# A change to a kernel

A Trainium2 kernel in Tile. Each change is traced through the code before it is run; then its result is given, and at the end why.

## The inputs

From the reference program:

~~~python
D_MODEL = 1024
BATCH = 1
SEQ = 1024
DEPTH = 1
EPS = 1e-6
N_BRANCH = 3
BRANCH_WIDTH = D_MODEL // 2
GLA_HEADS = 4
GLA_DV = BRANCH_WIDTH // GLA_HEADS
GLA_DK = GLA_DV // 2
GLA_RANK = 16
GLA_TAU = 16.0
GLA_CHUNK = 16
GLA_QK = GLA_HEADS * GLA_DK
GLA_V = GLA_HEADS * GLA_DV
SC_WIDTH = BRANCH_WIDTH
CONV_K = 3
DIL_PATTERNS = ((128, 1), (512, 4), (2048, 16))
DIL_GROUPS = len(DIL_PATTERNS)
DIL_HEADS = 4
DIL_HD = BRANCH_WIDTH // DIL_HEADS
DIL_W = DIL_GROUPS * DIL_HEADS * DIL_HD
DIL_BLOCK = 128
ROPE_THETA = 10000.0
D_FF = 2816
IN_SIZES = (GLA_QK, GLA_QK, GLA_V, GLA_V, GLA_RANK,
            SC_WIDTH, SC_WIDTH, SC_WIDTH,
            DIL_W, DIL_W, DIL_W)
IN_COLS = sum(IN_SIZES)
kernel_name = "hybrid_gated_gla_shortconv_dilated_attn"
_drawn_inputs = setup_inputs
def setup_inputs(seed: int = 0) -> dict:
    key = jax.random.key(seed)
    ks = jax.random.split(key, 24)
    f32 = jnp.float32
    def nrm(k, shape, scale):
        return jax.random.normal(k, shape, f32) * scale
    def gain(k, shape):
        return 1.0 + 0.02 * jax.random.normal(k, shape, f32)
    x = jax.random.normal(ks[0], (BATCH, SEQ, D_MODEL), f32)
    offset = jax.random.randint(ks[1], (BATCH, 1), 0, 4096, dtype=jnp.int32)
    positions = (offset + jnp.arange(SEQ, dtype=jnp.int32)[None, :]).astype(jnp.int32)
    return {
        "x": x,
        "positions": positions,
        "w_in": nrm(ks[2], (DEPTH, D_MODEL, IN_COLS), D_MODEL ** -0.5),
        "w_alpha_up": nrm(ks[3], (DEPTH, GLA_RANK, GLA_QK), GLA_RANK ** -0.5),
        "b_alpha": nrm(ks[4], (DEPTH, GLA_QK), 0.1),
        "gla_norm_g": gain(ks[5], (DEPTH, GLA_DV)),
        "sc_conv_w": nrm(ks[6], (DEPTH, CONV_K, SC_WIDTH), CONV_K ** -0.5),
        "w_gate": nrm(ks[7], (DEPTH, D_MODEL, N_BRANCH * D_MODEL), D_MODEL ** -0.5),
        "b_gate": nrm(ks[8], (DEPTH, N_BRANCH * D_MODEL), 0.02),
        "w_branch": nrm(ks[9], (DEPTH, N_BRANCH, BRANCH_WIDTH, D_MODEL), BRANCH_WIDTH ** -0.5),
        "w_mix_out": nrm(ks[10], (DEPTH, D_MODEL, D_MODEL), D_MODEL ** -0.5),
        "pre_mix_g": gain(ks[11], (DEPTH, D_MODEL)),
        "post_mix_g": gain(ks[12], (DEPTH, D_MODEL)),
        "pre_ffn_g": gain(ks[13], (DEPTH, D_MODEL)),
        "post_ffn_g": gain(ks[14], (DEPTH, D_MODEL)),
        "w_ff_gate": nrm(ks[15], (DEPTH, D_MODEL, D_FF), D_MODEL ** -0.5),
        "w_ff_up": nrm(ks[16], (DEPTH, D_MODEL, D_FF), D_MODEL ** -0.5),
        "ff_conv_w": nrm(ks[17], (DEPTH, CONV_K, D_FF), CONV_K ** -0.5),
        "ff_conv_b": nrm(ks[18], (DEPTH, D_FF), 0.02),
        "w_ff_down": nrm(ks[19], (DEPTH, D_FF, D_MODEL), D_FF ** -0.5),
    }
def setup_inputs(seed=0):
    import zlib
    import numpy as np
    out = dict(_drawn_inputs(seed))
    spreads = {}
    factors = {'b_alpha': 3.052,
     'gla_norm_g': 5.73,
     'b_gate': 8.0,
     'post_mix_g': 3.507,
     'pre_ffn_g': 3.299,
     'post_ffn_g': 4.964,
     'ff_conv_b': 4.892}
    for name, (base, spread) in spreads.items():
        noise = np.random.default_rng([zlib.crc32(name.encode()), seed]).standard_normal(out[name].shape)
        drawn = base * np.exp(spread * noise) if base else spread * noise
        out[name] = __import__('jax').numpy.asarray(drawn.astype(out[name].dtype))
    for name, factor in factors.items():
        out[name] = (out[name] * factor).astype(out[name].dtype)
    return out
~~~

## The kernel

This version passes the check below. Parts that the changes do not touch are left out, as marked.

~~~python
import math
from contextlib import ExitStack, nullcontext
import numpy as np
import concourse.bass as bass
from concourse import mybir
from concourse._compat import with_exitstack
F32 = mybir.dt.float32
F32R = mybir.dt.float32r
I32 = mybir.dt.int32
U8 = mybir.dt.uint8
AF = mybir.ActivationFunctionType
OP = mybir.AluOpType
T = 1024
D = 1024
FF = 2816
EPS = 1e-6
HD = 128
SCALE = HD ** -0.5
THETA = 10000.0
IN_COLS = 7696
COL_GQ, COL_GK, COL_GV, COL_GO, COL_A = 0, 256, 512, 1024, 1536
COL_SB, COL_SC, COL_SX = 1552, 2064, 2576
COL_DQ, COL_DK, COL_DV = 3088, 4624, 6160
NEG = -1.0e30
K_ID, K_MA, K_M2, K_INV = 0, 128, 384, 512
K_ALL = 513
M_ID, M_LV = 0, 128
M_ALL = 128 + 7 * 64
C_BG, C_SW, C_FW, C_FB, C_BA = 0, 24, 36, 102, 124
C_ALL = 126
# ... lines 31 to 48 left out
def two_pi_parts():
    parts, rest = [], 2.0 * math.pi
    for _ in range(5):
        e = math.floor(math.log2(rest))
        q = 2.0 ** (e - 5)
        v = math.floor(rest / q) * q
        parts.append(v)
        rest -= v
    parts.append(rest)
    return parts
@with_exitstack
def trunk(ctx: ExitStack, tc, x, positions, w_in, w_alpha_up, b_alpha, gla_norm_g, sc_conv_w,
# ... lines 61 to 63 left out
    V, S, G, PE = nc.vector, nc.scalar, nc.gpsimd, nc.tensor
    main = ctx.enter_context(tc.tile_pool(name="main", bufs=1))
    rawp = ctx.enter_context(tc.tile_pool(name="raw", bufs=3))
    wp = ctx.enter_context(tc.tile_pool(name="wp", bufs=2))
    sm = ctx.enter_context(tc.tile_pool(name="sm", bufs=2))
    psum = ctx.enter_context(tc.tile_pool(name="psum", bufs=1, space=bass.MemoryType.PSUM))
    dram = ctx.enter_context(tc.tile_pool(name="dram", bufs=1, space=bass.MemoryType.DRAM))
    def pt(tag, name):
        return psum.tile([128, 512], F32, name=name, tag=tag,
                         bufs={"g": 4, "s": 2, "t": 1, "o": 1}[tag])
    def slot(tag, shape, dt=F32, name=None):
        return main.tile(shape, dt, name=name or tag, tag=tag)
    d_sig = dram.tile([3 * D, T], F32, name="d_sig")
    d_ysc = dram.tile([512, T], F32, name="d_ysc")
    d_qk = dram.tile([2, 1536, T], F32, name="d_qk")
    d_gqk = dram.tile([512, T], F32, name="d_gqk")
    d_go = dram.tile([8, 128, 512], F32, name="d_go")
    d_v = dram.tile([3, T, 512], F32, name="d_v")
    d_x1 = dram.tile([T, D], F32, name="d_x1")
    d_act = dram.tile([FF, T], F32, name="d_act")
    d_st = [dram.tile([48, 128], F32, name=f"d_st{i}") for i in range(4)]
    d_c = [dram.tile([3, T], F32, name=f"d_c{i}") for i in range(4)]
    cst = main.tile([128, K_ALL], F32, name="cst")
# ... lines 87 to 90 left out
    mk = main.tile([128, M_ALL], U8, name="mk")
    identm = mk[:, :128]
    def row_bcast(dst, src, n, off=0):
        nc.sync.dma_start(dst, bass.AP(tensor=src.tensor, offset=src.offset + off, ap=[[0, 128], [1, n]]))
# ... lines 95 to 103 left out
    eps = main.tile([128, 1], F32, name="eps")
    V.memset(eps, EPS)
    S.activation(sm.tile([128, 1], F32, name="rq"), eps, AF.Sqrt)
    def rstd(ss, n, w=1):
        if w == 2:
            s1 = sm.tile([128, 1], F32, name="rs")
            V.tensor_tensor(s1, ss[:, :1], ss[:, 1:], op=OP.add)
            ss, w = s1, 1
        q = sm.tile([128, w], F32, name="rq")
        S.activation(q, ss, AF.Sqrt, bias=eps, scale=1.0 / n)
        v = sm.tile([128, w], F32, name="rv")
        V.tensor_scalar(v, ss, 1.0 / n, EPS, op0=OP.mult, op1=OP.add)
        r0 = sm.tile([128, w], F32, name="rr")
        V.reciprocal(r0, q)
        t = sm.tile([128, w], F32, name="rt")
# ... lines 119 to 124 left out
        r = sm.tile([128, w], F32, name="ro")
        V.tensor_tensor(r, r0, t, op=OP.mult)
        return r
    def split(h, l, src, eng=V):
        S.activation(h, src, AF.Copy)
        eng.tensor_tensor(l, src, h.bitcast(F32), op=OP.subtract)
    class W:
        pass
    def wload(aps, shape):
        raws = []
        for ap in aps:
            raws.append(rawp.tile([128, shape[0] // len(aps), shape[1]], F32, name="raw", tag="raw"))
            nc.sync.dma_start(raws[-1], ap)
        return raws
    def wunit(aps, shape, pool=None, raws=None, eng=V):
        u = W()
        a, n = shape
        if pool is None:
            u.h = wp.tile([128, a, n], F32R, name="wh", tag="wh")
            u.l = wp.tile([128, a, n], F32R, name="wl", tag="wl")
        else:
            u.h, u.l = pool
        step = a // len(aps)
        for i, ap in enumerate(aps):
            raw = raws[i] if raws else wload([ap], [step, n])[0]
            split(u.h[:, i * step:(i + 1) * step], u.l[:, i * step:(i + 1) * step], raw, eng)
        return u
    def cols_of(src, c0, n=256, k=8):
        v = src.rearrange("(k p) c -> p k c", p=128)
        h = k // 2
        return [v[:, :h, c0:c0 + n], v[:, h:k, c0:c0 + n]], [k, n]
    def wcols(src, c0, n=256, k=8):
        return wunit(*cols_of(src, c0, n, k))
    def gemm_row(ps, u, c0, kw, kx, xs, st, en):
        a, b = u.h[:, kw, c0:c0 + 128], u.l[:, kw, c0:c0 + 128]
        for h in range(2):
            PE.matmul(ps[h], a, xs[h][0][:, kx, :], start=st, stop=False)
        for h in range(2):
            PE.matmul(ps[h], a, xs[h][1][:, kx, :], start=False, stop=False)
        for h in range(2):
            PE.matmul(ps[h], b, xs[h][0][:, kx, :], start=False, stop=en)
    def gemm(wl_, c0, ks, xs, name):
        ps = [pt("g", f"{name}{h}") for h in range(2)]
        wh, wl = wl_
        nk = len(ks)
        for i, (kw, kx) in enumerate(ks):
            st, en = i == 0, i == nk - 1
            a = wh[:, kw, c0:c0 + 128]
# ... lines 173 to 180 left out
    def gemm_by_part(us, xs, name, n, out, tags=(["g"] * 4,) * 2):
        nc_ = 2 * len(us)
        for h in range(2):
            ps = [pt(tags[h][c], f"{name}{h}") for c in range(nc_)]
# ... lines 185 to 195 left out
    def block_sums(B, scratch, Ts):
        f = lambda h, c, j, cs: B[h][c][:, 4 * j:4 * j + 4, cs].bitcast(F32)
        for q in range(2):
# ... lines 199 to 204 left out
            V.tensor_tensor(t1, t1, f(0, 1, 0, cs), op=OP.subtract)
            split(*out(0), t1)
            G.tensor_tensor(f12, f22, f12, op=OP.subtract)
            V.tensor_tensor(f22, f22, t1, op=OP.subtract)
            split(*out(1), f22)
            V.tensor_tensor(t4, f(0, 0, 1, cs), f22, op=OP.subtract)
            G.tensor_tensor(t4, t4, f(0, 1, 1, cs), op=OP.add)
            split(*out(2), f12)
            split(*out(3), t4)
    def seven(src, c0, B, Ts, tmp, dst, use):
        v = src.rearrange("(k p) c -> p k c", p=128)
# ... lines 216 to 219 left out
        for i in range(2):
            sets.append([wp.tile([128, 4, 4, 128], F32R, name=n, tag=n) for n in ("wh", "wl")])
        op = lambda i: (sets[i // 4][0][:, i % 4], sets[i // 4][1][:, i % 4])
        split(*op(0), A11)
        split(*op(1), A12)
        G.tensor_tensor(s1, A21, A22, op=OP.add)
        split(*op(2), s1)
        G.tensor_tensor(s2, s1, A11, op=OP.subtract)
        split(*op(3), s2)
        G.tensor_tensor(s1, A12, s2, op=OP.subtract)
        split(*op(4), s1)
        G.tensor_tensor(A21, A11, A21, op=OP.subtract)
        split(*op(5), A21)
        split(*op(6), A22)
        blk = lambda j, l: (B[l][0][:, 4 * j:4 * j + 4], B[l][1][:, 4 * j:4 * j + 4])
        tt = lambda i: (Ts[i][:, 0], Ts[i][:, 1])
        def prod(ps, a, b, first):
            for k in range(4):
                for n, (x, y) in enumerate(((0, 0), (0, 1), (1, 0))):
                    PE.matmul(ps, a[x][:, k], b[y][:, k], start=first and k == 0 and n == 0,
                              stop=k == 3 and n == 2, skip_group_check=not first)
        X, Y, Z = pt("g", "sX"), pt("s", "sY"), pt("g", "sZ")
        prod(X, op(0), blk(0, 0), True)
# ... lines 243 to 260 left out
        def rest():
            prod(X, op(6), tt(3), False)
            use(1, 0, X)
        pending.append(rest)
    pending = []
    def last_product():
        while pending:
            pending.pop(0)()
    class Ring:
        def __init__(self, aps):
            self.aps, self.n = aps, 0
        def __call__(self, *_):
            self.n += 1
            return self.aps[(self.n - 1) % len(self.aps)]
    def halves_ring(tags=("t0", "t1", "t2")):
        ts = [slot(t, [128, 2, 512], name="ring") for t in tags]
        return Ring([t[:, i] for t in ts for i in range(2)])
    H = [[main.tile([128, 8, 512], F32R, name=f"H{h}{c}", tag=f"H{h}{c}") for c in "hl"] for h in range(2)]
    def to_channels(src, t, dst):
        hh, hl = dst[t // 4]
        c0 = (t % 4) * 128
        for q in range(2):
            p = pt("s", "tr")
            for k in range(4):
                PE.transpose(p[:, k * 128:(k + 1) * 128], src[:, (q * 4 + k) * 128:(q * 4 + k + 1) * 128], ident)
            pv = p.rearrange("p (k t) -> p k t", k=4)
            split(hh[:, q * 4:q * 4 + 4, c0:c0 + 128], hl[:, q * 4:q * 4 + 4, c0:c0 + 128], pv)
    gpre = slot("t0", [128, T], name="gpre")
    xg = [slot("G0", [128, 4, D], name="xg0"), slot("G1", [128, 4, D], name="xg1")]
# ... lines 290 to 302 left out
    for t in range(8):
        xt = xg[t // 4][:, t % 4]
        ss = sm.tile([128, 1], F32, name="ss")
# ... lines 306 to 322 left out
    cols = main.tile([128, C_ALL], F32, name="cols")
# ... lines 324 to 326 left out
    ggl = main.tile([128, 128], F32, name="ggl")
    row_bcast(ggl, gla_norm_g, 128)
    wup = main.tile([32, 256], F32, name="wup")
# ... lines 330 to 333 left out
    TS = [slot(f"G{i}", [128, 2, 4, 512], F32R, name=f"T{i}") for i in range(4)]
    STMP = [fr[:, 3, :512], fr[:, 3, 512:]]
    def gate_out(dt):
        def use(i, l, c, to=None):
            d = dt + i
            o = to if to is not None else (ring() if (i, l) == (1, 0) else c)
            S.activation(o, c, AF.Sigmoid, bias=cols[:, C_BG + d:C_BG + d + 1])
            nc.sync.dma_start(d_sig[d * 128:(d + 1) * 128, l * 512:l * 512 + 512], o)
        return use
# ... lines 343 to 348 left out
        def use_c(i, l, c):
            if (i, l) == (1, 0):
                S.activation(cx[1][:, hs(0)], c, AF.Copy)
        def use_x(i, l, c, jp=jp):
            V.tensor_tensor(cx[i][:, hs(l)], cx[i][:, hs(l)], c, op=OP.mult)
            if (i, l) in ((0, 1), (1, 0)):
                j = 2 * jp + i
                w = [cols[:, C_SW + 4 * a + j:C_SW + 4 * a + j + 1] for a in range(3)]
                S.activation(y[i], cx[i], AF.Copy, scale=w[2])
                V.scalar_tensor_tensor(y[i][:, 1:], cx[i][:, :T - 1], w[1], y[i][:, 1:], op0=OP.mult, op1=OP.add)
                V.scalar_tensor_tensor(y[i][:, 2:], cx[i][:, :T - 2], w[0], y[i][:, 2:], op0=OP.mult, op1=OP.add)
        def use_b(i, l, c, jp=jp):
            V.tensor_tensor(y[i][:, hs(l)], y[i][:, hs(l)], c, op=OP.mult)
            r = (2 * jp + i) * 128
            nc.sync.dma_start(d_ysc[r:r + 128, hs(l)], y[i][:, hs(l)])
# ... lines 364 to 368 left out
    pos = rawp.tile([128, T], I32, name="pos", tag="raw")
# ... lines 370 to 372 left out
    MAGIC = 1.5 * 2.0 ** 23
# ... lines 374 to 377 left out
    PI = 3.14159265
# ... lines 379 to 391 left out
    DIL = (1, 4, 16)
    SW = Ring([fr[:, 2, :512], fr[:, 2, 512:]])
# ... lines 394 to 409 left out
    for ch in range(0, 1536, 256):
        for w, col in enumerate((COL_DQ, COL_DK)):
            seven(w_in2, col + ch, H, TS, STMP, ring, rope_out(w, ch))
    def gla_out(w):
        def use(i, l, c):
            o = ring() if (i, l) == (1, 0) else c
            if w == 0 or o is not c:
                S.activation(o, c, AF.Copy, scale=0.125 if w == 0 else 1.0)
            r = (2 * w + i) * 128
            nc.sync.dma_start(d_gqk[r:r + 128, l * 512:l * 512 + 512], o)
        return use
    seven(w_in2, COL_GQ, H, TS, STMP, ring, gla_out(0))
    seven(w_in2, COL_GK, H, TS, STMP, ring, gla_out(1))
    vops = Ring([wp.tile([128, 2, 4, 256], F32R, name=n, tag=n) for n in ("wh", "wl", "wh", "wl")])
    vsrc = [fr[:, i].rearrange("p (k c) -> p k c", k=4) for i in range(4)]
    vsrc = Ring(vsrc + [rawp.tile([128, 4, 256], F32, name="vsrc", tag="raw") for i in range(3)])
    vout = Ring([slot(t, [128, T], name="vout") for t in ("t0", "t1", "t2")])
    def seven_tok(g):
        v = w_in2.rearrange("(k p) c -> p k c", p=128)
        c0 = COL_DV + 512 * g
        A = {}
# ... lines 431 to 435 left out
        def op(src):
            o = vops()
            split(o[:, 0], o[:, 1], src)
            return o
        def add(o, a, b, how=OP.subtract):
            G.tensor_tensor(o, a, b, op=how)
            return o
        blk = lambda j, l: (H[l][0][:, 4 * j:4 * j + 4], H[l][1][:, 4 * j:4 * j + 4])
        tt = lambda i: (TS[i][:, 0], TS[i][:, 1])
        def prod(ps, a, b, first):
            for t in range(4):
                o = ps[t // 2][:, t % 2 * 256:t % 2 * 256 + 256]
                ts = slice(t * 128, t * 128 + 128)
                for k in range(4):
                    for n, (x, y) in enumerate(((0, 0), (1, 0), (0, 1))):
                        PE.matmul(o, b[y][:, k, ts], a[:, x, k], start=first and t % 2 == 0 and k == 0 and n == 0,
                                  stop=k == 3 and n == 2, skip_group_check=not first or t % 2 == 1)
        def copy(c, ps):
            for h in range(2):
                S.activation(c[:, h * 512:h * 512 + 512], ps[h], AF.Copy)
        def plus(c, ps):
            for h in range(2):
                V.tensor_tensor(c[:, h * 512:h * 512 + 512], c[:, h * 512:h * 512 + 512], ps[h], op=OP.add)
        def store(c, i, l):
            nc.sync.dma_start(d_v[g, l * 512:l * 512 + 512, i * 256:i * 256 + 256].rearrange("(t p) e -> p t e", p=128),
                              c.rearrange("p (t e) -> p t e", t=4))
        X = [pt("g", "vX") for h in range(2)]
# ... lines 463 to 466 left out
        Y = [pt("s", "vY") for h in range(2)]
# ... lines 468 to 470 left out
        Z = [pt("g", "vZ") for h in range(2)]
# ... lines 472 to 484 left out
        def rest():
            prod(X, o, tt(3), False)
            c21 = vout()
            copy(c21, X)
            store(c21, 1, 0)
# ... lines 490 to 494 left out
    PQ = slot("G1", [128, 4, T], name="gPQ")
    for j in range(4):
        nc.sync.dma_start(qk[:, j], d_gqk[j * 128:(j + 1) * 128])
    wa_raw = rawp.tile([128, 8, 16], F32, name="wa_raw", tag="raw")
    wa = rawp.tile([128, 8, 32], F32R, name="wa", tag="raw")
    nc.sync.dma_start(wa_raw, w_in2.rearrange("(k p) c -> p k c", p=128)[:, :, COL_A:COL_A + 16])
    split(wa[:, :, :16], wa[:, :, 16:], wa_raw)
    alow = slot("t0", [32, T], name="alow")
    ps = [pt("g", "al") for h in range(2)]
# ... lines 504 to 531 left out
    def tok_piece(u, name, tp):
        p = pt("g", name).rearrange("p (a c) -> p a c", a=2)
        for a in range(2):
            t = 2 * tp + a
            hh, hl = H[t // 4]
            cs = slice((t % 4) * 128, (t % 4) * 128 + 128)
            for k in range(8):
                PE.matmul(p[:, a], hh[:, k, cs], u.h[:, k], start=k == 0, stop=False)
                PE.matmul(p[:, a], hh[:, k, cs], u.l[:, k], start=False, stop=False)
                PE.matmul(p[:, a], hl[:, k, cs], u.h[:, k], start=False, stop=k == 7)
        return p
    def pieces():
        for n in range(2):
            u = wcols(w_in2, COL_GV + n * 256)
            for tp in (2, 3, 0, 1):
                S.activation(gv[:, 2 * tp:2 * tp + 2, n * 256:n * 256 + 256], tok_piece(u, "gvp", tp), AF.Copy)
                yield
        for n in range(2):
            u = wcols(w_in2, COL_GO + n * 256)
            for tp in (2, 3, 0, 1):
# ... lines 552 to 556 left out
                nc.sync.dma_start(d_go[n * 4 + tp], sg)
                yield
    Sb = slot("G2", [128, 8, 4, 128], name="Sb")
    G.memset(Sb, 0.0)
# ... lines 561 to 565 left out
    def gla_diag():
        for bp in range(4):
            for w in range(2):
                bs = slice(w * 64, w * 64 + 64)
                p = pt("s", "gd").rearrange("p (c i) -> p c i", i=128)
                for c in range(4):
                    ts = slice((2 * bp + c // 2) * 128, (2 * bp + c // 2) * 128 + 128)
                    PE.matmul(p[:, c], qk[bs, 2 + c % 2, ts], qk[bs, c % 2, ts], start=True, stop=True)
                V.copy_predicated(Sb[:, 2 * bp:2 * bp + 2].rearrange("p b (a w) i -> p w (b a) i", w=2)[:, w],
                                  identm[:, None, :].to_broadcast([128, 4, 128]), p)
# ... lines 576 to 609 left out
    gla_diag()
    next(more)
    for l in range(7):
        gla_level(l)
        for _ in range(2 if l else 3):
            next(more, None)
    for _ in more:
        pass
    def again(src, j, hi, lo, eng=V):
        raw = rawp.tile([128, T], F32, name="yr", tag="raw")
        nc.sync.dma_start(raw, src[j * 128:(j + 1) * 128])
        split(hi, lo, raw, eng)
    yh, yl, zh, zl = [main.tile([128, 4, T], F32R, name=f"y{t}", tag=t) for t in ("H0h", "H0l", "H1h", "H1l")]
    for j in range(4):
        again(d_ysc, j, zh[:, j], zl[:, j], G)
    b4 = slot("G4", [128, 4, T], name="dE")
    wps = Ring([wp.tile([128, 2, 4, 256], F32R, name=n, tag=n) for n in ("wh", "wl")])
    m01 = [wp.tile([128, 2, T], F32, name="m01", tag=n) for n in ("wh", "wl")]
    m01 = [t[:, i] for t in m01 for i in range(2)] + [b4[:, i] for i in range(4)]
    dec = sm.tile([128, 2, 8], F32, name="dec", bufs=1)
# ... lines 630 to 635 left out
    for bp in range(4):
        p = pt("s", "kT")
        for bb in range(2):
            for a in range(2):
                PE.transpose(p[:, bb * 256 + a * 128:bb * 256 + a * 128 + 128],
                             PQ[:, 2 + a, (2 * bp + bb) * 128:(2 * bp + bb) * 128 + 128], ident)
        S.activation(kin[:, 2 * bp:2 * bp + 2], p.rearrange("p (b c) -> p b c", c=256), AF.Copy)
    ssg = sm.tile([128, 32], F32, name="ssg", bufs=1)
# ... lines 644 to 651 left out
            if b:
                PE.matmul(p, qk[bs, h // 2, b * 128:b * 128 + 128], state[bs, h // 2], start=False, stop=True)
        if b < 7:
            p2 = pt("s", "gst")[:, :256].rearrange("p (a e) -> p a e", a=2)
            for h in range(4):
                bs = slice((h % 2) * 64, (h % 2) * 64 + 64)
                PE.matmul(p2[bs, h // 2], kin[:, b, h * 64:h * 64 + 64], gv[:, b, h * 128:h * 128 + 128],
                          start=True, stop=True)
            new = states[:, b % 2]
            for a in range(2):
                if b:
                    V.scalar_tensor_tensor(new[:, a], state[:, a], dec[:, a, b:b + 1], p2[:, a],
                                           op0=OP.mult, op1=OP.add)
                else:
                    V.tensor_copy(new[:, a], p2[:, a])
            state = new
        for h in range(4):
            S.activation(gv[:, b, h * 128:h * 128 + 128], po[h % 2][:, h // 2], AF.Square,
                         accum_out=ssg[:, 4 * b + h:4 * b + h + 1])
        for w in range(2):
            V.tensor_copy(gv[:, b].rearrange("p (a w e) -> p a w e", w=2, e=128)[:, :, w], po[w])
    rg = rstd(ssg, 128, 32)
    for n in range(2):
        for tp in range(4):
            sg = gsg()
            nc.sync.dma_start(sg, d_go[n * 4 + tp])
            y4 = gv[:, 2 * tp:2 * tp + 2, n * 256:n * 256 + 256].rearrange("p b (h e) -> p b h e", h=2)
            r4 = rg.rearrange("p (b h) -> p b h", h=4)[:, 2 * tp:2 * tp + 2, 2 * n:2 * n + 2]
            V.tensor_tensor(y4, y4, r4[:, :, :, None].to_broadcast([128, 2, 2, 128]), op=OP.mult)
            sgv = sg.rearrange("p (a c) -> p a c", a=2)
            G.tensor_tensor(sgv, sgv, gv[:, 2 * tp:2 * tp + 2, n * 256:n * 256 + 256], op=OP.mult)
            pT = pt("s", "yT")
            for h in range(2):
                for a in range(2):
                    PE.transpose(pT[:, h * 256 + a * 128:h * 256 + a * 128 + 128], sgv[:, a, h * 128:h * 128 + 128], ident)
            ts = slice(tp * 256, tp * 256 + 256)
            split(yh[:, 2 * n:2 * n + 2, ts], yl[:, 2 * n:2 * n + 2, ts], pT.rearrange("p (h t) -> p h t", h=2))
    b0 = slot("G0", [128, 4, T], name="dA")
    b1 = slot("G1", [128, 4, T], name="dB")
    b2 = slot("G2", [128, 4, T], name="dC")
    b3 = slot("G3", [128, 4, T], name="dD")
    QK = Ring([b0[:, i] for i in range(4)] + [b1[:, i] for i in range(2)])
    VB = Ring([b2[:, i] for i in range(4)])
    OT = [b3[:, i] for i in range(4)] + [b1[:, i] for i in (2, 3)]
    SP = [slot(t, [128, 2, 512], name="sp") for t in ("t0", "t2")]
    SP = Ring([t[:, i] for t in SP for i in range(2)])
    PTs = slot("t1", [128, 2, 512], name="pts")
    def own(ap, g, h=None):
        return ap if g == 0 else ap.rearrange("p (m r) -> p r m", r=DIL[g])
    ORDER = [(j, g) for j in range(4) for g in (0, 1, 2)]
    qs, ks, vs = [[None] * 12 for _ in range(3)]
    def load_qk(n, w):
        j, g = ORDER[n]
        dst = QK()
        r = (g * 4 + j) * 128
        if g == 2 and w == 0:
            for h in range(2):
                nc.sync.dma_start(dst.rearrange("p (r h m) -> p h r m", h=2, r=16)[:, h],
                                  d_qk[w, r:r + 128, h * 512:h * 512 + 512].rearrange("p (r m) -> p r m", r=16))
        else:
            nc.sync.dma_start(dst, d_qk[w, r:r + 128])
        (qs, ks)[w][n] = dst
    def load_v(n):
        j, g = ORDER[n]
        dst = VB().rearrange("p (b e) -> p b e", b=8)
        v = d_v[g][:, j * 128:j * 128 + 128]
        if g == 0:
            nc.sync.dma_start(dst, v.rearrange("(b p) e -> p b e", p=128))
        elif g == 1:
            for h in range(2):
                nc.sync.dma_start(dst[:, h::2], v[h * 512:h * 512 + 512].rearrange("(p r) e -> p r e", r=4))
        else:
            w = v.rearrange("(m b r) e -> r m b e", b=8, r=2)
            for r in range(2):
                nc.sync.dma_start(dst[r * 64:r * 64 + 64], w[r])
        vs[n] = dst
    def keys(x, g, b0, b1):
        if g == 0:
            return x[:, b0 * 128:b1 * 128]
        if g == 1:
            return x.rearrange("p (h r m) -> p r h m", h=2, r=4)[:, b0 // 2, b0 % 2:b0 % 2 + b1 - b0]
        return x.rearrange("p (h r m) -> p r h m", h=2, r=16)[:, 2 * b0:2 * b0 + 2]
    stats = [None] * 4
    steps = {}
    def place(s):
        return (s // 4, s % 4, *ORDER[s // 4])
    def scores(s):
        n, bp, j, g = place(s)
        if s % 12 == 0:
            stats[j] = sm.tile([128, 48], F32, name="st", bufs=3)
        st_ = stats[j]
        q, k = qs[n], ks[n]
        ps = pt("s", "ds").rearrange("p (b m) -> p b m", b=2)
        sb = SP().rearrange("p (b m) -> p b m", b=2)
        prev = [(b > 0 if g == 0 else b % 2 == 1) if g < 2 else False for b in (2 * bp, 2 * bp + 1)]
        for bb in range(2):
            b = 2 * bp + bb
            lo = 0 if prev[bb] else 128
            PE.matmul(ps[:, bb, lo:], q[:, b * 128:b * 128 + 128] if g == 2 else keys(q, g, b, b + 1), keys(k, g, b - 1 + lo // 128, b + 1), start=True, stop=True)
        for bb in range(2):
            b = 2 * bp + bb
            lo = 0 if prev[bb] else 128
            m = mask2 if g == 2 else maskA[:, lo:]
            cm = g * 16 + b
            V.tensor_tensor_reduce(out=sb[:, bb, lo:], in0=ps[:, bb, lo:], in1=m, scale=1.0, scalar=-3.0e38,
                                   op0=OP.add, op1=OP.max, accum_out=st_[:, cm:cm + 1])
            nm = sm.tile([128, 1], F32, name="nm", bufs=4)
            V.tensor_scalar(nm, st_[:, cm:cm + 1], -SCALE, None, op0=OP.mult)
            S.activation(sb[:, bb, lo:], sb[:, bb, lo:], AF.Exp, bias=nm, scale=SCALE,
                         accum_out=st_[:, cm + 8:cm + 9])
        steps[s] = sb, prev
    def turn(s):
        sb, prev = steps[s]
        pT = pt("to"[s % 2], "pT")
        parts = [(bb, w) for bb in range(2) for w in range(2) if w == 1 or prev[bb]]
        for i, (bb, w) in enumerate(parts):
            PE.transpose(pT[:, i * 128:i * 128 + 128], sb[:, bb, w * 128:w * 128 + 128], ident)
        S.activation(PTs[:, s % 2, :len(parts) * 128], pT[:, :len(parts) * 128], AF.Copy)
        steps[s] = parts, prev
    def values(s):
        n, bp, j, g = place(s)
        parts, prev = steps.pop(s)
        if bp % 2 == 0:
            steps["po"] = pt("g", "po")
        po = steps["po"]
        for i, (bb, w) in enumerate(parts):
            b = 2 * bp + bb
            c = (b % 4) * 128
            PE.matmul(po[:, c:c + 128], vs[n][:, b - 1 + w], PTs[:, s % 2, i * 128:i * 128 + 128],
                      start=w == 0 or not prev[bb], stop=w == 1)
        if bp % 2 == 1:
            ot = OT[j % 2 * 3 + g]
            hf = bp // 2
            if g == 0:
                S.activation(ot[:, hf * 512:hf * 512 + 512], po, AF.Copy)
            else:
                m = DIL[g] // 2
                S.activation(own(ot, g)[:, hf * m:hf * m + m], po.rearrange("p (r m) -> p r m", r=m), AF.Copy)
    def combine(j):
        st_, VT, RR, out = stats[j], places["vt"], places["rr"], places["yd"][j]
        ot = OT[j % 2 * 3:j % 2 * 3 + 3]
        pS = pt("t", "pS")
        PE.transpose(pS[:48, :128], st_, ident)
        sT = VT[:48, :128]
        V.tensor_copy(sT, pS[:48, :128])
        nc.sync.dma_start(d_st[j], sT)
        R = RR[:, :768].rearrange("p (g s i) -> p g s i", g=3, s=2)
        dv = d_st[j].rearrange("(g s b) i -> g (s b i)", g=3, s=2)
        yield
        for g in range(3):
            r = DIL[g]
            nc.sync.dma_start(R[:8, g].rearrange("p s (r m) -> p (s r) m", r=r),
                              dv[g].rearrange("(s r q m) -> q (s r) m", s=2, r=r, q=8))
        yield
        yield
        tok = lambda g, s: R[:8, g, s].rearrange("p (r m) -> p m r", r=DIL[g])
        as_ = lambda ap, g: ap.rearrange("p (m r) -> p m r", r=DIL[g])
        M, Dn = RR[:8, 768:896], RR[:8, 896:]
        V.tensor_tensor(as_(M, 1), as_(R[:8, 0, 0], 1), tok(1, 0), op=OP.max)
        V.tensor_tensor(as_(M, 2), as_(M, 2), tok(2, 0), op=OP.max)
        cw = VT[:8, 128:512].rearrange("p (g i) -> p g i", g=3)
        for g in range(3):
            V.tensor_tensor(as_(cw[:, g], g), tok(g, 0), as_(M, g), op=OP.subtract)
        S.activation(cw, cw, AF.Exp, scale=SCALE)
        yield
        for g in range(3):
            V.tensor_tensor(tok(g, 1), tok(g, 1), as_(cw[:, g], g), op=OP.mult)
        V.tensor_tensor(as_(Dn, 1), as_(R[:8, 0, 1], 1), tok(1, 1), op=OP.add)
        V.tensor_tensor(as_(Dn, 2), as_(Dn, 2), tok(2, 1), op=OP.add)
        V.reciprocal(M, Dn)
        V.tensor_tensor(cw, cw, M[:, None, :].to_broadcast([8, 3, 128]), op=OP.mult)
        nc.sync.dma_start(d_c[j].rearrange("g (q i) -> q g i", i=128), cw)
        yield
        cbs = places["cb"] + [out]
        for g in range(3):
            dc = d_c[j][g]
            nc.sync.dma_start(cbs[g], bass.AP(tensor=dc.tensor, offset=dc.offset, ap=[[0, 128], [1, T]]))
        yield
        for g in range(3):
            V.tensor_tensor(ot[g], ot[g], cbs[g], op=OP.mult)
            if g:
                V.tensor_tensor(ot[g] if g == 1 else out, ot[g - 1], ot[g], op=OP.add)
            yield
    halves_of = lambda a, b: [(a[:, :, h * 512:h * 512 + 512], b[:, :, h * 512:h * 512 + 512]) for h in range(2)]
    SG = Ring([b1[:, 0], b1[:, 1]])
    def branch_unit(b, dp):
        u = W()
        o = wps()
        u.h, u.l = o[:, 0], o[:, 1]
        raw = rawp.tile([128, 4, 256], F32, name="raw", tag="raw")
        nc.sync.dma_start(raw, w_br2[b * 512:b * 512 + 512].rearrange("(k p) c -> p k c", p=128)[:, :, dp * 256:dp * 256 + 256])
        split(u.h, u.l, raw)
        return u
    EARLY = 20
    PACE = [1] * 16 + [0, 1] * 16
    units, sigs = {}, {}
    def ahead(i):
        if i < 24 and i not in sigs:
            b, d = (1, 0, 2)[i // 8], i % 8
            if d % 2 == 0:
                units[i // 2] = branch_unit(b, d // 2)
            sigs[i] = SG() if b == 2 else rawp.tile([128, T], F32, name="sg", tag="raw")
            nc.sync.dma_start(sigs[i], d_sig[b * D + d * 128:b * D + (d + 1) * 128])
    def proj(i0, X, first):
        for d in range(8):
            i = i0 + d
            b = (1, 0)[i // 8]
            ahead(i)
            u, sg = units[i // 2], sigs[i]
            ps = [pt("g", f"p{b}{h}") for h in range(2)]
            for k in range(4):
                gemm_row(ps, u, d % 2 * 128, k, k, X, k == 0, k == 3)
                if k == 1 and i < 15:
                    ahead(i + 1)
                if k < 3:
                    yield
            o = m01[d] if first else sg
            for h in range(2):
                hs = slice(h * 512, h * 512 + 512)
                V.tensor_tensor(o[:, hs], sg[:, hs], ps[h], op=OP.mult)
            if not first:
                G.tensor_tensor(m01[d], m01[d], sg, op=OP.add)
            yield
    places = {}
    def filler():
        yield from proj(0, halves_of(zh, zl), True)
        t = [main.tile([128, 4, T], F32, name=f"c{t}", tag=t) for t in ("H1h", "H1l")]
        places["cb"] = [t[0][:, i] for i in range(2)]
        places["rr"] = t[0][:, 2]
        places["vt"] = t[0][:, 3]
        places["yd"] = [t[1][:, i] for i in range(4)]
        yield from proj(8, halves_of(yh, yl), False)
    rest = filler()
    for _ in range(EARLY):
        next(rest)
    for n in range(2):
        load_qk(n, 0)
        load_qk(n, 1)
        load_v(n)
    last = [None]
    def queued(f, *a):
        n0 = len(nc.cur_bb.bb.instructions)
        with tc.issue_after(last[0]) if last[0] is not None else nullcontext():
            f(*a)
        last[0] = next((i for i in reversed(nc.cur_bb.bb.instructions[n0:]) if i.engine == mybir.EngineType.PE), last[0])
    queued(scores, 0)
    queued(scores, 1)
    queued(next, rest)
    queued(scores, 2)
    queued(next, rest)
    queued(turn, 0)
    sums = []
    for s in range(48):
        if s < 47:
            queued(turn, s + 1)
        if PACE[s]:
            queued(next, rest, None)
        if s + 3 < 48:
            queued(scores, s + 3)
        queued(values, s)
        for _ in range(PACE[s] - 1):
            queued(next, rest, None)
        n = s // 4 + 2
        if s % 4 == 0 and n < 12:
            load_qk(n, 0)
            load_qk(n, 1)
            load_v(n)
        if s % 12 == 11:
            sums.append(combine(s // 12))
        if sums and places and s < 47:
            queued(next, sums[0], None)
            if sums[0].gi_frame is None:
                sums.pop(0)
    dh = slot("G0", [128, 4, T], F32R, name="dh")
    dl = slot("G2", [128, 4, T], F32R, name="dl")
    X2 = halves_of(dh, dl)
    for c in sums[:-1]:
        for _ in c:
            pass
    for i, _ in enumerate(sums[-1]):
        queued(next, rest, None)
        if i < 3:
            split(dh[:, i], dl[:, i], places["yd"][i])
    split(dh[:, 3], dl[:, 3], places["yd"][3])
    for _ in rest:
        pass
    Mg = [[main.tile([128, 8, 512], F32R, name=f"M{h}{c}", tag=f"H{h}{c}") for c in "hl"] for h in range(2)]
    def merge(d, ps):
        m = sigs[16 + d]
        for h in range(2):
            hs = slice(h * 512, h * 512 + 512)
            V.tensor_tensor(m[:, hs], m[:, hs], ps[h], op=OP.mult)
            V.tensor_tensor(m[:, hs], m[:, hs], m01[d][:, hs], op=OP.add)
            split(Mg[h][0][:, d], Mg[h][1][:, d], m[:, hs])
    ahead(16)
    ahead(17)
    ps = [[pt("g", f"p2{h}") for h in range(2)] for _ in range(2)]
    for ks_ in (range(3), range(3, 4)):
        for d in range(2):
            for k in ks_:
                gemm_row(ps[d], units[8], d * 128, k, k, X2, k == 0, k == 3)
    for d in range(8):
        ahead(16 + d + 1)
        if d > 1:
            p = gemm((units[8 + d // 2].h, units[8 + d // 2].l), d % 2 * 128, [(k, k) for k in range(4)], X2, "p2")
        merge(d, p if d > 1 else ps[d])
    v = w_mix2.rearrange("(k p) c -> p k c", p=128)
    mixw = [[None, None], [None, None]]
    def mix_unit(n, i, tag=None):
        pool = None
        if tag:
            w = slot(tag, [128, 2, 4, 512], F32R, name="mw")
            pool = w[:, 0], w[:, 1]
        mixw[n][i] = wunit([v[:, 4 * i + 2 * j:4 * i + 2 * j + 2, n * 512:n * 512 + 512] for j in range(2)], [4, 512],
                           pool=pool)
    mix_unit(0, 0)
    mix_unit(0, 1, "G3")
    mix_unit(1, 0)
    mix_unit(1, 1, "G4")
    gb = slot("G2", [128, 4, T], name="gb")
    row_bcast(gb[:, 0], post_mix_g, D)
    row_bcast(gb[:, 1], pre_ffn_g, D)
    F = [None, None]
    def mix_tile(t):
        hh, hl = Mg[t // 4]
        cs = slice((t % 4) * 128, (t % 4) * 128 + 128)
        ps = [pt("g", "mx") for n in range(2)]
        for n, k in [(n, k) for n in range(2) for k in range(8)]:
            wh, wl = mixw[n][k // 4].h[:, k % 4], mixw[n][k // 4].l[:, k % 4]
            PE.matmul(ps[n], hh[:, k, cs], wh, start=k == 0, stop=False)
            PE.matmul(ps[n], hh[:, k, cs], wl, start=False, stop=False)
            PE.matmul(ps[n], hl[:, k, cs], wh, start=False, stop=k == 7)
        return ps
    def norms(t, ps):
        xt = slot("t0", [128, D], name="xt")
        nc.sync.dma_start(xt, x2[t * 128:(t + 1) * 128])
        x1 = gb[:, 2 + t % 2]
        ss2 = sm.tile([128, 2], F32, name="ss2")
        h2 = slot(("t1", "t2")[t % 2], [128, D], name="h2")
        for n in range(2):
            S.activation(h2[:, n * 512:n * 512 + 512], ps[n], AF.Square, accum_out=ss2[:, n:n + 1])
        r = rstd(ss2, D, 2)
        for n in range(2):
            ns = slice(n * 512, n * 512 + 512)
            V.scalar_tensor_tensor(x1[:, ns], ps[n], r, gb[:, 0, ns], op0=OP.mult, op1=OP.mult)
        V.tensor_tensor(x1, x1, xt, op=OP.add)
        nc.sync.dma_start(d_x1[t * 128:(t + 1) * 128], x1)
        ss = sm.tile([128, 1], F32, name="ss")
        S.activation(h2, x1, AF.Square, accum_out=ss)
        r = rstd(ss, D)
        V.scalar_tensor_tensor(h2, x1, r, gb[:, 1], op0=OP.mult, op1=OP.mult)
        return h2
    def into_channels(t, h2):
        if t == 0:
            F[0] = [slot("G0", [128, 8, 512], F32R, name="F0h"), slot("G1", [128, 8, 512], F32R, name="F0l")]
        if t == 4:
            F[1] = [main.tile([128, 8, 512], F32R, name=f"F1{c}", tag=f"H0{c}") for c in "hl"]
        to_channels(h2, t, F)
    ps = mix_tile(0)
    for t in range(8):
        h2 = norms(t, ps)
        if t < 7:
            ps = mix_tile(t + 1)
        into_channels(t, h2)
    NCH = 11
    fb = slot("G2", [128, 4, T], name="fb")
    FT = [slot(t, [128, 2, 4, 512], F32R, name="FT") if t[0] == "G" else
          main.tile([128, 2, 4, 512], F32R, name="FT", tag=t) for t in ("H1h", "H1l", "G4", "G3")]
    def conv(ft, y, ps, hs=(0, 1)):
        w = [cols[:, C_FW + 22 * a + ft:C_FW + 22 * a + ft + 1] for a in range(3)]
        for h in hs:
            yy = y[:, h * 512:h * 512 + 512]
            S.activation(yy, ps[h], AF.Copy, scale=w[2])
            V.scalar_tensor_tensor(yy[:, 1:], ps[h][:, :511], w[1], yy[:, 1:], op0=OP.mult, op1=OP.add)
            V.scalar_tensor_tensor(yy[:, 2:], ps[h][:, :510], w[0], yy[:, 2:], op0=OP.mult, op1=OP.add)
            if h:
                V.scalar_tensor_tensor(yy[:, :1], ps[0][:, 511:], w[1], yy[:, :1], op0=OP.mult, op1=OP.add)
                V.scalar_tensor_tensor(yy[:, :2], ps[0][:, 510:], w[0], yy[:, :2], op0=OP.mult, op1=OP.add)
            S.activation(yy, yy, AF.Gelu_apprx_tanh, bias=cols[:, C_FB + ft:C_FB + ft + 1])
    first = [wcols(w_fg2, 0), wcols(w_fu2, 0)]
    pg = [[None, None], [None, None]]
    ys = [slot(t, [128, T], name="fy") for t in ("t0", "t1")]
    def gate_or_value(c, h, ps):
        f = c % 2
        if c < 2:
            pg[f][h] = ps
            conv(f, ys[f], pg[f], (h,))
        else:
            hs = slice(h * 512, h * 512 + 512)
            V.tensor_tensor(ys[f][:, hs], ys[f][:, hs], ps, op=OP.mult)
            if h:
                nc.sync.dma_start(d_act[f * 128:(f + 1) * 128], ys[f])
    gemm_by_part(first, F, "fg", 512, gate_or_value, [["g", "g", "t", "o"]] * 2)
    block_sums(F, fb, FT)
    ring = halves_ring()
    yring = Ring([fb[:, i] for i in (0, 1, 3)])
    STMP = [fb[:, 2, :512], fb[:, 2, 512:]]
    for c in range(1, NCH):
        got = {}
        y = [yring(), yring()]
        def use_g(i, l, ap, c=c, y=y, got=got):
            got[i, l] = ap
            if (i, l) in ((0, 1), (1, 0)):
                conv(2 * c + i, y[i], (got[i, 0], got[i, 1]))
        def use_u(i, l, ap, c=c, y=y):
            hs = slice(l * 512, l * 512 + 512)
            V.tensor_tensor(y[i][:, hs], y[i][:, hs], ap, op=OP.mult)
            if (i, l) in ((0, 1), (1, 0)):
                r = (2 * c + i) * 128
                nc.sync.dma_start(d_act[r:r + 128], y[i])
        seven(w_fg2, c * 256, F, FT, STMP, ring, use_g)
        seven(w_fu2, c * 256, F, FT, STMP, ring, use_u)
    last_product()
    acc = [main.tile([128, 2, 4, 512], F32, name="acc", tag=t) for t in ("H1h", "H1l")]
    C11, C12, C21, C22 = [t[:, i] for t in acc for i in range(2)]
    srcs = []
    for t in ("G0", "G1", "H0h"):
        u = slot(t, [128, 2, 2, 2, 512], name="src")
        srcs.append([u[:, i] for i in range(2)])
    tmps = [slot(t, [128, 2, 512], name="tmp") for t in ("t0", "t1", "t2")]
    pairs = Ring([(*u, t[:, 0], t[:, 1]) for u, t in zip(srcs, tmps)])
    places = [wp.tile([128, 4, 512], F32R, name=n, tag=n) for n in ("wh", "wl")]
    fb = slot("H0l", [128, 2, 4, 512], F32R, name="ops")
    places += [fb[:, i] for i in range(2)]
    places += [wp.tile([128, 4, 512], F32R, name=n, tag=n) for n in ("wh", "wl")]
    for t in ("G2", "G4", "G3"):
        fb = slot(t, [128, 2, 4, 512], F32R, name="ops")
        places += [fb[:, i] for i in range(2)]
    places = Ring(places)
    gpost = rawp.tile([128, D], F32, name="gpost", tag="raw")
    row_bcast(gpost, post_ffn_g, D)
    last_x1, order, taken = [], [], {}
    LEAD = 3
    behind = []
    def finish(t, ys):
        xt = rawp.tile([128, D], F32, name="x1r", tag="raw") if t < 4 else last_x1[t - 4]
        nc.sync.dma_start(xt, d_x1[t * 128:(t + 1) * 128])
        ss2 = sm.tile([128, 2], F32, name="ss2")
        for n in (1, 0):
            S.activation(pt("t", "sq"), ys[n], AF.Square, accum_out=ss2[:, n:n + 1])
        r = rstd(ss2, D, 2)
        for n in range(2):
            ns = slice(n * 512, n * 512 + 512)
            V.scalar_tensor_tensor(ys[n], ys[n], r, gpost[:, ns], op0=OP.mult, op1=OP.mult)
            (V if t >= 6 else G).tensor_tensor(ys[n], ys[n], xt[:, ns], op=OP.add)
            nc.sync.dma_start(out2[t * 128:(t + 1) * 128, ns], ys[n])
    def down(cs, first, last):
        n = len(cs)
        src = [pairs() for c in cs]
        v2 = [[d_act[(2 * c + f) * 128:(2 * c + f + 1) * 128] for f in range(2)] for c in cs]
        w2 = [[w_fd2[(2 * c + f) * 128:(2 * c + f + 1) * 128] for f in range(2)] for c in cs]
        for f in range(2):
            for j in range(n):
                for x, v in zip(src[j][:2], (v2, w2)):
                    nc.sync.dma_start(x[:, f].rearrange("p a t -> p (a t)"), v[j][f])
        def operands(i, j):
            a, b, s, t = src[j]
            a11, a21, a12, a22 = a[:, 0, 0], a[:, 0, 1], a[:, 1, 0], a[:, 1, 1]
            b11, b12, b21, b22 = b[:, 0, 0], b[:, 0, 1], b[:, 1, 0], b[:, 1, 1]
            def sub(o, x, y, eng=G, op=OP.subtract):
                if eng is not G:
                    eng.tensor_tensor(o, x, y, op=op)
                    return
                with tc.issue_after(behind[0].ins) if behind else nullcontext():
                    behind[:] = [eng.tensor_tensor(o, x, y, op=op)]
            eb = V if first else G
# ... lines 1118 to 1138 left out
        def product(i):
            ops = []
            order.append(i)
            for j in range(n):
                o = places()
                for x, p in enumerate(operands(i, j)):
                    with tc.issue_after(taken[order[-1 - LEAD]].ins) if len(order) > LEAD and order[-1 - LEAD] in taken else nullcontext():
                        split(o[:, 2 * x], o[:, 2 * x + 1], p)
                ops.append(o)
            return ops
        def tile(ps, ops, t, start):
            ts = slice(t * 128, t * 128 + 128)
            for j, o in enumerate(ops):
                for x, (a, b) in enumerate(((0, 2), (0, 3), (1, 2))):
                    PE.matmul(ps, o[:, a, ts], o[:, b], start=start and j == 0 and x == 0,
                              stop=j == n - 1 and x == 2, skip_group_check=not start)
        def into(c, t, ps, fresh=False):
            if first and fresh:
                return S.activation(c[:, t], ps, AF.Copy)
            return V.tensor_tensor(c[:, t], c[:, t], ps, op=OP.add)
        if last:
            last_x1[:] = [src[j][i][:, f].rearrange("p a t -> p (a t)") for j in range(2) for f in (1, 0) for i in range(2)][:4]
        X = [pt("g", "fX") for t in range(4)]
# ... lines 1162 to 1167 left out
        Y = side()
# ... lines 1169 to 1172 left out
        Z = side()
# ... lines 1174 to 1187 left out
        def p7(t):
            tile(X[t], o7, t, False)
            taken[7] = into(C22, t, X[t])
# ... lines 1191 to 1202 left out
_INS = ['x', 'positions', 'w_in', 'w_alpha_up', 'b_alpha', 'gla_norm_g', 'sc_conv_w', 'w_gate', 'b_gate',
        'w_branch', 'w_mix_out', 'pre_mix_g', 'post_mix_g', 'pre_ffn_g', 'post_ffn_g',
        'w_ff_gate', 'w_ff_up', 'ff_conv_w', 'ff_conv_b', 'w_ff_down']
_OUTS = [((1, 1024, 1024), 'float32')]
def kernel(**inputs):
# ... lines 1208 to 1214 left out
    for name, a in given:
        arrays[f"in_{name}_dram"] = a
        args.append(nc.dram_tensor(f"in_{name}_dram", a.shape, mybir.dt.from_np(a.dtype), kind="ExternalInput").ap())
    for i, (shape, dtype) in enumerate(_OUTS):
        dt = mybir.dt.from_np(np.dtype(dtype))
        args.append(nc.dram_tensor(f"out_{i}_dram", shape, dt, kind="ExternalOutput").ap())
    with _tile.TileContext(nc) as tc:
        trunk(tc, *args)
    r = _run(nc, [arrays], core_ids=[0])
    return r.results[0]["out_0_dram"]
~~~

## The check

Each version is built for the chip and then run in the instruction-level simulator with its race detector on. The run must end, and the outputs must be finite and agree with the reference within bounds. A version can fail by a data race, a semaphore race, a deadlock, NaN or inf, wrong values, a read of memory that it has not written, or a refusal by the build. The simulator fills memory that was never written with NaN and refuses most reads of bytes that still belong to an earlier tile. Tile gives a tile its slot at its first write; tiles of one tag take their slots in the order in which the code first writes them, while other ready work may be reordered; a deadlock over slots is found when the kernel is built.

## Change 1, to the kernel above

~~~diff
--- before.py
+++ after.py
@@ -829,9 +829,10 @@
         yield
         for g in range(3):
             V.tensor_tensor(ot[g], ot[g], cbs[g], op=OP.mult)
+            yield
             if g:
                 V.tensor_tensor(ot[g] if g == 1 else out, ot[g - 1], ot[g], op=OP.add)
-            yield
+                yield
     halves_of = lambda a, b: [(a[:, :, h * 512:h * 512 + 512], b[:, :, h * 512:h * 512 + 512]) for h in range(2)]
     SG = Ring([b1[:, 0], b1[:, 1]])
     def branch_unit(b, dp):
@@ -840,7 +841,7 @@
         u.h, u.l = o[:, 0], o[:, 1]
         raw = rawp.tile([128, 4, 256], F32, name="raw", tag="raw")
         nc.sync.dma_start(raw, w_br2[b * 512:b * 512 + 512].rearrange("(k p) c -> p k c", p=128)[:, :, dp * 256:dp * 256 + 256])
-        split(u.h, u.l, raw)
+        split(u.h, u.l, raw, G)
         return u
     EARLY = 20
     PACE = [1] * 16 + [0, 1] * 16
@@ -901,6 +902,10 @@
     queued(next, rest)
     queued(turn, 0)
     sums = []
+    def nextof(c):
+        with tc.high_priority():
+            queued(next, c, None)
+        return c.gi_frame is not None
     for s in range(48):
         if s < 47:
             queued(turn, s + 1)
@@ -919,7 +924,7 @@
         if s % 12 == 11:
             sums.append(combine(s // 12))
         if sums and places and s < 47:
-            queued(next, sums[0], None)
+            nextof(sums[0])
             if sums[0].gi_frame is None:
                 sums.pop(0)
     dh = slot("G0", [128, 4, T], F32R, name="dh")
@@ -928,10 +933,12 @@
     for c in sums[:-1]:
         for _ in c:
             pass
-    for i, _ in enumerate(sums[-1]):
+    i = 0
+    while nextof(sums[-1]):
         queued(next, rest, None)
-        if i < 3:
-            split(dh[:, i], dl[:, i], places["yd"][i])
+        i += 1
+        if i <= 3:
+            split(dh[:, i - 1], dl[:, i - 1], places["yd"][i - 1])
     split(dh[:, 3], dl[:, 3], places["yd"][3])
     for _ in rest:
         pass
~~~

### Trace

1. The diff, hunk by hunk.
- Hunk 1 (`combine`): a `yield` now follows each `ot[g] * cbs[g]` multiply and each add, 5 in place of 3. Touches `OT` (views of `b3`, tag G3, and `b1[:, 2]`, `b1[:, 3]`, tag G1), `cbs`, `out` (tag H1l).
- Hunk 2 (`branch_unit`): the subtract in `split` moves from VectorE to GpSimd. Touches `wps` tiles (tags wh, wl) and `raw`.
- Hunk 3: new `nextof`, which advances a generator inside `tc.high_priority()`.
- Hunk 4: the main loop advances `sums[0]` through `nextof`.
- Hunk 5: the tail loop becomes `while nextof(sums[-1])`, splitting `yd[i-1]` for i = 1..3.

2. Number the calls of `next` on the new `combine`.
- c1: transpose, copy, DMA to `d_st[j]`. c2: loads of `R`. c3: nothing. c4: max, subtract, Exp. c5: weights, DMA to `d_c[j]`. c6: loads of `cbs`.
- c7: `ot[0] *= cbs[0]`. c8: `ot[1] *= cbs[1]`. c9: `ot[1] = ot[0] + ot[1]`. c10: `ot[2] *= cbs[2]`. c11: `out = ot[1] + ot[2]`. c12: the generator ends and is popped.
- The old form had c7, c8, c9 as the three trips and ended at c10. A combine now takes 12 calls in place of 10.

3. When does `places` become true? `proj` yields 4 times per d, so 32 times for the first `proj`. The 33rd `next(rest)` fills `places`. Before the loop there are `EARLY` = 20 calls plus 2, so 22. `PACE[s]` is 1 for s < 16, so step s makes call 23 + s, and call 33 falls at s = 10. `places` is filled before the first append at s = 11.

4. Run the main loop, one `nextof` per step.
- `combine(0)` is appended at s = 11; c1 at s = 11, c11 at s = 21, c12 at s = 22, popped there.
- `combine(1)` is appended at s = 23, with `sums` empty; c1 at 23, c11 at 33, c12 at 34.
- `combine(2)` is appended at s = 35; c1 at 35, c11 at 45, c12 at 46, and `s < 47` still holds, so it is popped.
- At s = 47 `combine(3)` is appended and not advanced. `sums` is `[combine(3)]`, and `sums[:-1]` is empty.
The 12 calls fill the 12-step period exactly; no combine starts later than before.

5. Does the longer combine read `OT` after `values` has overwritten it? `combine(j)` uses `OT[j % 2 * 3 : j % 2 * 3 + 3]`; `values` writes `OT[j % 2 * 3 + g]` when `bp % 2 == 1`.
- j = 0 uses OT[0..2], last read at s = 21. The next writer is `values` for j = 2, n = 6, s = 24..27, first write at s = 25.
- j = 1 uses OT[3..5], last read at s = 33. j = 3 starts at n = 9, first write at s = 37.
- j = 2 is last read at s = 45 and has no later `values` writer.
In each case the trace order puts the reads first, and Tile records the write-after-read edge from that order.

6. Shared scratch between consecutive combines: `VT`, `RR`, `cb[0]`, `cb[1]`. `combine(0)` last reads `cb[1]` at c8 (s = 18), `combine(1)` loads it at c6 (s = 28). `RR` is last read at c5 and reloaded at the next c2. `stats` has `bufs=3`: `stats[j]` is made in `scores(12j)`, at loop step 12j − 3 for j > 0, and read at c1, at step 12j + 11 for j < 3, which step 4 shows unchanged. `cbs[2]` is `out` itself: loaded at c6, read at c10, overwritten at c11, the same order as before.

7. PSUM tag t (`bufs` 1). `pS` is written and copied out within c1, at s = 11, 23, 35. `turn(s + 1)` at the start of those steps uses `"to"[s % 2]` with index 12, 24, 36, tag t; its `pT` is read by the `S.activation` in the same call. `pS` therefore follows a tile whose reader is already traced. The added yields lie after c6 and hold no PSUM tile open.

8. The tail loop. `nextof` returns true while the generator is suspended, so for c1..c11: 11 trips, i = 1..11. The splits of `yd[0]`, `yd[1]`, `yd[2]` come at i = 1, 2, 3, after c1, c2, c3 as in the old `enumerate` form. Their writers are c11 at s = 21, 33, 45, all earlier. c12 ends the loop, and `split(dh[:, 3], dl[:, 3], places["yd"][3])` follows c11 of `combine(3)`. `dh` (G0) and `dl` (G2) take slots whose last readers, `scores(47)` and `values(47)`, are traced already.

9. Calls of `rest`: 22 + 16 + 16 = 54 by s = 47, and 64 yields in all. The tail makes 11 calls: 55..64 yield, and call 65 ends the generator, returning the default `None`. `for _ in rest` then runs no trip. No work is lost.

10. GpSimd in `branch_unit`. The op is `tensor_tensor(l, src, h.bitcast(F32), subtract)` with `raw`, `u.h`, `u.l` all in SBUF, [128, 4, 256], from partition 0. The Trainium skill, GPSIMD Engine Reference, denies this engine PSUM and says each core works on its own 16 partitions for `tensor_tensor`. A GpSimd write to an F32R tile is already built in `again(d_ysc, j, zh[:, j], zl[:, j], G)`. `h` comes from ScalarE and `l` is read by `gemm_row` on TensorE, both tracked edges. The neighbour on GpSimd is `G.tensor_tensor(m01[d], m01[d], sg, op=OP.add)`, which is the last reader of a raw-tag `sg`. Can the split wait for a raw slot that only a later GpSimd op frees? At i = 9, `ahead(10)` takes `raw` and `sigs[10]` while `sigs[9]` is live: three slots of `bufs=3`. The older holders, `sigs[8]` and the `raw` taken in `ahead(8)`, are freed by the add for i = 8 and by that `raw`'s own split, both traced before this split, so the waits point backwards.

11. `tc.high_priority()` appears in no printed line of the passing kernel, and the Trainium skill does not say what it does. The printed use wraps ops whose data edges are fixed at trace time. The `issue_after` chain in `queued` adds edges only to earlier TensorE instructions, and the only slot `combine` takes is `pS`, whose tag keeps its written order. A changed priority reorders ready work only. Whether the method exists cannot be settled from the printed lines.

12. Weighing. No certain fault was found. The riskiest new access is the late read of `OT` at c11, closed by the pop at s = 22 and 34 before the `S.activation` writes in `values` at s = 25 and 37, and by c12 of `combine(2)` fitting at s = 46 under `s < 47`. The remaining risks are a build-time slot deadlock under the new priorities or a refusal of the new call, both possible and neither shown by the code. The version is expected to pass.

Verdict before the run: it passes the check (chance of passing: 85 in 100).

### Result

The version passed the check.

## Why change 1 passed

A near version read memory that it had not written, or went out of bounds:

~~~text
RuntimeError: Attempt to read data for sbuf tensor cH1l_8069 (id: 377) accessed memory that's potentially conflicting with
  - yH1l_7216 (line 622, id: 309)
~~~

From that version to this one:

~~~diff
--- before.py
+++ after.py
@@ -905,7 +905,6 @@
     def nextof(c):
         with tc.high_priority():
-            n0 = len(nc.cur_bb.bb.instructions)
             queued(next, c, None)
-        return len(nc.cur_bb.bb.instructions) > n0
+        return c.gi_frame is not None
     for s in range(48):
         if s < 47:
~~~

The weakest place is the exit test of the new tail loop, `while nextof(sums[-1])`. It must drive `combine(3)` to its end before `split(dh[:, 3], dl[:, 3], places["yd"][3])`. That view of tile `cH1l` is first written on the 6th advance (the load of `cbs[2]`, which is `out`) and gets its result on the 11th.

`return c.gi_frame is not None` keeps this right. It is true for 11 advances and false on the 12th, when the generator ends.

The near version returned `len(nc.cur_bb.bb.instructions) > n0`. `combine` has two consecutive `yield` lines after the loads of `R`, so its 3rd advance traces nothing. The loop ended after 2 trips and `combine(3)` was abandoned. The split then read `yd[3]`, which nothing had written under the name `cH1l`. The bytes still belonged to `yH1l` (`zl`), the earlier tile of tag H1l, and the message names these two tiles. It names no instruction, but in the printed code this split is the only read of a part of `cH1l` that nothing had written. `dh[:, 2]` and `dl[:, 2]` were also left unsplit.

The rule comes from the check and the message: most reads of bytes still owned by an earlier tile are refused. The advance counts come from the code. The main loop ignores the return value and pops on `gi_frame`. On a chip: not run.

The trace in hindsight. Step 8 decided it: "true while the generator is suspended", with step 2's empty c3.

Step 8 is false on one point: for `dh` (G0), "last readers, `scores(47)`". n = 11 takes `QK` calls 22 and 23, ring entries 4 and 5, in `b1` (G1). G0's last reader is `scores(43)`, also traced earlier.

Step 12 closes the c11 read by "writes in `values` at s = 25 and 37". Those writes hit `OT[0]` and `OT[3]`, last read at c9. The c11 operands are next written at s = 29, 33 and 41, 45.

Step 11 is false in "the only slot `combine` takes is `pS`". A tile gets its slot at its first write, and `combine(0)` makes the first writes of `cH1h` (the copy into `VT` at c1) and `cH1l` (the load of `cbs[2]` at c6). The earlier holders `zh` and `zl` are last read by the first `proj`, traced before s = 10, so those waits point backwards.

Step 10 leaned on precedent for the F32R write, and step 11 left `tc.high_priority()` open. The pass settles both for build and simulator, with no slot deadlock.

To carry over. When a `for` over a generator that traces instructions becomes a `while` with its own exit test, number the advances, including those that trace nothing. Check that the test stays true until the advance that writes what the next line reads.
